# A change to a kernel

A Trainium2 kernel in Tile. Each change is traced through the code before it is run; then its result is given, and at the end why.

## The inputs

From the reference program:

~~~python
D_MODEL = 1024
BATCH = 1
SEQ = 512
DEPTH = 2
DEC_BATCH = 8
DEC_SEQ = 4
PAST_LEN = 4096
PAGE_SIZE = 128
D_PLE = 256
EPS = 1e-6
A_GROUPS = 4
D_A = D_MODEL // 2
A_CH = D_A // A_GROUPS
CHUNK = 128
D_B = D_MODEL // 2
CONV_W = 3
C_GROUPS = 4
D_C = D_MODEL // 2
C_CH = D_C // C_GROUPS
POOL_WINDOWS = (2, 4, 8, 16)
MAX_WIN = 16
N_BRANCH = 3
SPLITS = (D_A, 2 * D_A, 2 * D_A + D_B, 2 * D_A + 2 * D_B, 2 * D_A + 3 * D_B, 2 * D_A + 3 * D_B + D_C)
D_IN_TOTAL = 2 * D_A + 3 * D_B + D_C + N_BRANCH * D_MODEL
D_FF = 2816
kernel_name = 'hybrid_chunkmlp_conv_pool_decoder_step'
_drawn_inputs = setup_inputs
def setup_inputs(seed: int = 0) -> dict:
    key = jax.random.key(seed)
    ks = iter(jax.random.split(key, 48))
    def nrm(shape, scale):
        return jax.random.normal(next(ks), shape, jnp.float32) * scale
    def gain(shape):
        return 1.0 + nrm(shape, 0.05)
    L = DEPTH
    return {
        'x_prompt': nrm((BATCH, SEQ, D_MODEL), 1.0),
        'x_sample': nrm((DEC_BATCH, DEC_SEQ, D_MODEL), 1.0),
        'state_conv': nrm((L, DEC_BATCH, CONV_W - 1, D_B), 1.0),
        'state_pool': nrm((L, DEC_BATCH, MAX_WIN - 1, D_C), 1.0),
        'p_prompt': nrm((L, BATCH, SEQ, D_PLE), 1.0),
        'p_sample': nrm((L, DEC_BATCH, DEC_SEQ, D_PLE), 1.0),
        'g_ffn1': gain((L, D_MODEL)),
        'w_ffn1_up': nrm((L, D_MODEL, 2 * D_FF), D_MODEL ** -0.5),
        'w_ffn1_down': nrm((L, D_FF, D_MODEL), D_FF ** -0.5),
        'g_mix': gain((L, D_MODEL)),
        'w_in': nrm((L, D_MODEL, D_IN_TOTAL), D_MODEL ** -0.5),
        'a_ln_g': gain((L, D_A)),
        'a_ln_b': nrm((L, D_A), 0.02),
        'a_ws': nrm((L, A_GROUPS, CHUNK, CHUNK), 0.5 * CHUNK ** -0.5),
        'a_bs': 1.0 + nrm((L, A_GROUPS, CHUNK), 0.1),
        'a_out': nrm((L, D_A, D_MODEL), D_A ** -0.5),
        'b_conv': nrm((L, CONV_W, D_B), CONV_W ** -0.5),
        'b_out': nrm((L, D_B, D_MODEL), D_B ** -0.5),
        'c_w': nrm((L, C_GROUPS, C_CH, C_CH), C_CH ** -0.5),
        'c_scale': 1.0 + nrm((L, D_C), 0.1),
        'c_out': nrm((L, D_C, D_MODEL), D_C ** -0.5),
        'w_o': nrm((L, D_MODEL, D_MODEL), D_MODEL ** -0.5),
        'g_ffn2': gain((L, D_MODEL)),
        'w_ffn2_up': nrm((L, D_MODEL, 2 * D_FF), D_MODEL ** -0.5),
        'w_ffn2_down': nrm((L, D_FF, D_MODEL), D_FF ** -0.5),
        'g_ple': gain((L, D_MODEL)),
        'w_ple_gate': nrm((L, D_MODEL, D_MODEL), D_MODEL ** -0.5),
        'w_ple_proj': nrm((L, D_PLE, D_MODEL), D_PLE ** -0.5),
        'g_final': gain((D_MODEL,)),
    }
def setup_inputs(seed=0):
    import zlib
    import numpy as np
    out = dict(_drawn_inputs(seed))
    spreads = {}
    factors = {'a_ln_b': 2.895, 'g_ffn2': 2.754, 'g_ple': 20.954}
    for name, (base, spread) in spreads.items():
        noise = np.random.default_rng([zlib.crc32(name.encode()), seed]).standard_normal(out[name].shape)
        drawn = base * np.exp(spread * noise) if base else spread * noise
        out[name] = __import__('jax').numpy.asarray(drawn.astype(out[name].dtype))
    for name, factor in factors.items():
        out[name] = (out[name] * factor).astype(out[name].dtype)
    return out
~~~

## The kernel

This version passes the check below. Parts that the changes do not touch are left out, as marked.

~~~python
from collections import deque
import numpy as np
import concourse.bass as bass
import concourse.tile as tile
from concourse import mybir
F32 = mybir.dt.float32
F32R = mybir.dt.float32r
AF = mybir.ActivationFunctionType
ALU = mybir.AluOpType
PSUM = bass.MemoryType.PSUM
P = 128
L = 2
D = 1024
KD = D // P
SEQ = 512
NS = 8
TS = 4
T = SEQ + NS * TS
HT = T // 2
# ... lines 20 to 24 left out
EPS = 1e-6
# ... lines 26 to 34 left out
LOADS = 9
USE_MERGE = 57
AHEAD = 4
MAX_AHEAD = 24
EXTRA = 0, 2, 0, 2, 0, 2, 2, 0
# ... lines 40 to 47 stand in the diff
PB_CS = PB_GF + KD
PB_CW = PB_CS + L * G
PB_IC = PB_CW + L * 3 * G
PB_N = PB_IC + LB
SI_C = G * NS * CB
# ... lines 53 to 59 left out
Z_U, Z_V, Z_B, Z_C, Z_XB, Z_XC, Z_G = 0, 4, 8, 12, 16, 20, 24
PRODUCTS = (("W21", "B11"), ("R2", "T3"), ("R3", "T2"), ("W22", "B21"), ("R1", "T1"), ("W12", "T4"), ("R4", "B22"))
N_WEIGHTS = L * (2 * (D * 2 * DFF + DFF * D) + D * 48 * P + 3 * SEQ * D + G * P * P + 2 * D * D + NPLE * P * D)
def _places(seq):
    places = []
    off = 0
    for i, (kind, spec) in enumerate(seq):
# ... lines 67 to 69 left out
        places.append((at, u0))
# ... lines 71 to 80 left out
class Inputs:
    def __init__(self, gain):
        self.gain = gain
        self.sets, self.tiles, self.sl, self.zs, self.fs = [], [], [], [], []
class Kern:
    def __init__(self, nc, ins, outs, sb, pp, plan=None):
        self.nc, self.ins, self.outs = nc, ins, outs
        self.sb = sb
        self.dry = plan is None
# ... lines 90 to 92 left out
        self.keep = False
        self.extra = 0
        self.names = 0
        self.free = deque(range(NSLOT))
        self.owner = {}
# ... lines 98 to 108 stand in the diff
        self.mv = self.mk([P, 5, 8], "mv")
        self.cst = self.mk([P, NS * (CB + TS)], "cst")
        self.cso = self.mk([P, SO_CN], "cso")
        self.u = -1
        self.cur = None
# ... lines 114 to 118 left out
        self.later = []
# ... lines 120 to 124 left out
    def mk(self, shape, name, dt=F32):
        return self.sb.tile(shape, dt, tag=name, name=name)
    def slot(self, dt=F32, shape=(P, T)):
        self.used += 1
        if self.dry:
            self.use[-1] = max(self.use[-1], self.used)
            return NULL, 0
        return self.alloc(dt, shape)
    def alloc(self, dt, shape=(P, T)):
        i = self.free.popleft()
        self.names += 1
        return self.sb.tile(list(shape), dt, tag=f"s{i}", name=f"s{i}_{self.names}"), i
    def drop(self, *slots):
        self.used -= len(slots)
        if not self.dry:
            self.release(slots)
# ... lines 141 to 149 stand in the diff
        for f in due:
            f()
        self.bg_credit += len(self.bg) / self.bg_ticks
        self.bg_ticks = max(1, self.bg_ticks - 1)
        while self.bg and self.bg_credit > 0:
# ... lines 155 to 160 left out
    def flush(self):
        while self.bg or self.later:
            while self.bg:
                self.bg.popleft()()
            self.tick()
# ... lines 166 to 180 left out
    def load(self, u):
# ... lines 182 to 187 left out
        elif w in ("W12", "W21", "W22"):
            t = self.new_raw(w, u0, 1 if w == "W12" else 2)
            dma(out=t, in_=src(("W11", "W12", "W21", "W22").index(w), 4))
        if w in ("R3", "R2"):
# ... lines 192 to 194 left out
            self.nc.gpsimd.dma_start(out=t, in_=src(1 if w == "R1" else 2, 4), accum_op=ALU.add)
    def split_add(self, u):
        w, _, u0 = self.weight(u)
# ... lines 198 to 202 left out
    def split_hi(self, u):
        w, _, u0 = self.weight(u)
        self.ops[u] = a, b = self.alloc(F32R), self.alloc(F32R)
        self.nc.scalar.activation(a[0][:, :UC], self.read_raw(w, u0), AF.Copy)
    def split_lo(self, u):
        w, _, u0 = self.weight(u)
# ... lines 209 to 217 left out
    def unit(self, entry):
# ... lines 219 to 221 left out
        if self.dry:
            self.seq.append(entry)
            self.use.append(self.used)
            return NULL, NULL
        self.release(self.held)
        to = self.u + AHEAD
        for v in range(self.n_st[3], self.n_st[3] + (self.extra if entry[0] == "P" else 0)):
            if to < v <= self.u + MAX_AHEAD and self.fits(v + 1):
                to = v
        for i, d in ((3, 0), (2, 1), (1, 2), (0, 2 + LOADS)):
            while self.n_st[i] <= min(to + d, len(self.seq) - 1):
# ... lines 233 to 235 left out
        return tuple(t[0][:, :UC] for t in pair)
# ... lines 237 to 251 left out
    def mm3(self, ps, w, xs, first, last):
        wh, wl = w
        xh, xl = xs
        for i, (a, b) in enumerate(((wl, xh), (wh, xh), (wh, xl))):
            for h in range(2):
                bh = b[h] if isinstance(b, tuple) else b[:, h * HT:(h + 1) * HT]
                self.nc.tensor.matmul(ps[:, h, :HT], a, bh,
                                      start=first and i == 0, stop=last and i == 2)
    def gemm(self, outs, kouter=False, hooks=()):
        pst = self.bank(len(outs))
        hooks = dict(hooks)
        n = 0
        if kouter:
            order = [(k, i) for k in range(len(outs[0][3])) for i in range(len(outs))]
        else:
            order = [(k, i) for i, o in enumerate(outs) for k in range(len(o[3]))]
        for k, i in order:
            name, l, m, xs, k0 = outs[i]
            self.mm3(pst[i], self.take(name, l, k0 + k, m), xs[k], k == 0, k == len(xs) - 1)
# ... lines 271 to 276 stand in the diff
        xh, xl = xs
        for i, (a, b) in enumerate(((wl, xh), (wh, xh), (wh, xl))):
            self.nc.tensor.matmul(ps, a, b, start=first and i == 0, stop=last and i == 2, skip_group_check=go_on)
    def s_unit(self, i, name, l, m1, m2):
        assert self.left == 0
        return self.unit(("S", (i, name, l, m1, m2)))
    @staticmethod
    def pv(ps):
        return ps[:, :, :HT]
    @staticmethod
    def v2(ap):
        return ap.rearrange("p (h c) -> p h c", h=2)
    def split_to(self, src, hi, lo, scale=None):
        nc = self.nc
        if scale is None:
            nc.scalar.activation(hi, src, AF.Copy)
            nc.vector.tensor_sub(lo, src, hi.bitcast(F32))
        else:
            nc.scalar.activation(hi, src, AF.Copy, scale=scale)
            nc.vector.scalar_tensor_tensor(lo, src, scale, hi.bitcast(F32), op0=ALU.mult, op1=ALU.subtract)
    def rpair(self):
        return self.slot(F32R), self.slot(F32R)
    def split_new(self, src, scale=None):
        a, b = self.rpair()
        hi, lo = a[0][:, :], b[0][:, :]
        self.split_to(src, hi, lo, scale)
        return (hi, lo), (a, b)
    def split_later(self, t_, aps, sls, wait=0):
        nc = self.nc
        a, b = self.rpair()
        hi, lo, src = a[0][:, :], b[0][:, :], t_[0][:, :]
        aps.append((hi, lo))
        sls.extend((a, b))
        def first():
            nc.scalar.activation(hi, src, AF.Copy)
        def fin():
            nc.vector.tensor_sub(lo, src, hi.bitcast(F32))
            self.drop(t_)
        if wait:
            self.later.append((wait, first))
        else:
            first()
        self.later.append((wait + 1, fin))
    def gain(self, l, which, m):
        o = (l * 4 + which) * KD + m
        return self.par[:, o:o + 1]
# ... lines 323 to 346 left out
    def s_inputs(self, gain, full):
        nc = self.nc
        h1, h2 = slice(0, HT), slice(HT, T)
        inp = Inputs(gain)
        sets, tiles, sl, zs = inp.sets, inp.tiles, inp.sl, inp.zs
        def steps(q):
# ... lines 353 to 366 left out
            def hi_b():
# ... lines 368 to 373 left out
                else:
# ... lines 375 to 378 left out
                    tiles.append(((a[0][:, h1], z[:, h1]), (a[1][:, h1], z[:, h2])))
                st["b"].append((E2[:, :], b[0][:, :], b[1][:, :], g2))
                tiles.append((b[0][:, :], b[1][:, :]))
                for src, hi, lo, g in st["b"]:
                    nc.scalar.activation(hi, src, AF.Copy, scale=g)
                st["a"] = a
                for n, t, h in (("B11", a, h1), ("B21", b, h1), ("B22", b, h2)):
                    sets[q][n] = (t[0][:, h], t[1][:, h])
            def lo_b():
                for src, hi, lo, g in st["b"]:
                    if full:
                        nc.vector.tensor_sub(lo, src, hi.bitcast(F32))
                    else:
                        nc.vector.scalar_tensor_tensor(lo, src, g, hi.bitcast(F32), op0=ALU.mult, op1=ALU.subtract)
            def sums():
                A, E = (e[0] for e in st["e"])
                st["t"] = self.slot()
                B = st["t"][0]
                nc.vector.tensor_sub(B[:, h2], A[:, h2], E[:, h2])
                nc.vector.tensor_sub(B[:, h1], B[:, h2], A[:, h1])
                nc.vector.tensor_sub(A[:, h1], A[:, h1], A[:, h2])
                nc.vector.tensor_add(A[:, h2], E[:, h1], B[:, h1])
                self.drop(st["e"][1])
            def hi_t():
                A, B = st["e"][0][0], st["t"][0]
                c = own(*self.rpair())
                if full:
                    d = own(*self.rpair())
                    t1, t4 = ((d[0][:, h], d[1][:, h]) for h in (h1, h2))
                    st["h"] = ((A[:, :], d[0][:, :], d[1][:, :]), (B[:, :], c[0][:, :], c[1][:, :]))
                else:
                    a, d = st["a"], own(self.slot(F32R))
                    t1, t4 = (a[0][:, h2], a[1][:, h2]), (d[0][:, h1], d[1][:, h2])
                    st["h"] = ((A[:, h1], *t1), (B[:, :], c[0][:, :], c[1][:, :]), (A[:, h2], *t4))
                for src, hi, lo in st["h"]:
                    nc.scalar.activation(hi, src, AF.Copy)
                sets[q].update(T1=t1, T2=(c[0][:, h1], c[1][:, h1]), T3=(c[0][:, h2], c[1][:, h2]), T4=t4)
            def lo_t():
                for src, hi, lo in st["h"]:
                    nc.vector.tensor_sub(lo, src, hi.bitcast(F32))
                self.drop(st["e"][0], st["t"])
# ... lines 420 to 422 left out
        inp.fs = [steps(q) for q in range(KD // 2)]
        return inp
    @staticmethod
    def skew(fs, lo, hi):
        n = len(fs)
# ... lines 428 to 437 stand in the diff
        nc.vector.tensor_mul(r, r, t)
    def tok(self, i):
        return slice(i * P, min((i + 1) * P, T))
    def rms_sum(self, ps, i0=0, i1=5):
        nc = self.nc
# ... lines 443 to 451 stand in the diff
            nc.vector.tensor_scalar_mul(self.diag[0][:, w], self.ident[:, P - (w.stop - w.start):], self.cols[:, 16 + i:17 + i])
    def rms_bc(self, ps, i0=0, i1=5):
        nc = self.nc
        for i in range(i0, i1):
            w = self.tok(i)
            o = ps[:, 0, w] if i < 4 else ps[:, 1, :T - SEQ]
            nc.tensor.matmul(o, self.ones[:, :], self.diag[0][:, w], start=True, stop=True)
        a, b = i0 * P, min(i1 * P, SEQ)
        nc.scalar.activation(self.rstd[:, a:b], ps[:, 0, a:b], AF.Copy)
# ... lines 461 to 520 stand in the diff
        t_, o_ = self.slot(), self.slot()
        t, o = t_[0], o_[0]
        a, b = self.rpair()
        hi, lo = a[0][:, :], b[0][:, :]
        hs.append((hi, lo))
        hsl.extend((a, b))
        def dz():
            nc.scalar.activation(t[:, :], t[:, :], AF.Silu)
        def d1():
            nc.vector.tensor_mul(o[:, :], o[:, :], t[:, :])
        def d2():
            nc.scalar.activation(hi, o[:, :], AF.Copy)
        def d3():
            nc.vector.tensor_sub(lo, o[:, :], hi.bitcast(F32))
            self.drop(t_, o_)
        def d0():
# ... lines 537 to 564 stand in the diff
        up, dn = f"w_ffn{which}_up", f"w_ffn{which}_down"
        plain = N_PLAIN if self.start else 1
        def down(m, hs, hsl, j0, last=False):
            pst = self.gemm([(dn, l, m, hs, j0), (dn, l, m + 1, hs, j0)], kouter=last and m == 0)
            for i in range(2):
                xm = self.v2(self.x[m + i][:, :])
                nc.vector.scalar_tensor_tensor(xm, self.pv(pst[i]), 0.5, xm, op0=ALU.mult, op1=ALU.add)
            if last:
# ... lines 573 to 575 left out
            if m == KD - 2:
                self.drop(*hsl)
        todo = deque()
        j0 = 0
        for n in FF_PARTS:
            hs, hsl = [], []
            items = len(todo)
            for i in range(n):
# ... lines 584 to 592 stand in the diff
            j0 += n
        self.flush()
        self.drop(*inp.sl)
        self.extra = EXTRA[1]
        while todo:
            down(*todo.popleft(), last=True)
    def layer_consts(self, l):
        nc = self.nc
        q = nc.gpsimd
        nc.sync.dma_start(out=self.wst[:, :, :], in_=self.ins["wst"][l])
        nc.sync.dma_start(out=self.wsd[:, :, :], in_=self.ins["wsd"][l])
        q.affine_select(self.wst[:, :, :], self.wst[:, :, :], pattern=[[0, G], [1, P]],
# ... lines 605 to 613 left out
    def to_seq(self, ps, buf, sbuf, lb):
        nc = self.nc
        r = self.rstd
        n1 = SEQ - HT
        sv = self.nt(sbuf, lb + TS)
        parts = ((buf[:, lb:lb + HT], ps[:, 0, :HT], r[:, :HT]),
                 (buf[:, lb + HT:lb + SEQ], ps[:, 1, :n1], r[:, HT:SEQ]),
                 (sv[:, :, lb:], self.nt(ps[:, 1, n1:HT], TS), self.nt(r[:, SEQ:], TS)))
        for o, i, f in parts:
            nc.vector.tensor_mul(o, i, f)
        return sv
    def mix(self, l, inp, nxt):
        nc = self.nc
        xg, xs = inp.tiles, inp.sl
        st_in = self.slot()
        nc.gpsimd.dma_start(out=st_in[0][:, :SI_N], in_=self.ins["st_in"][l])
        full = self.s_inputs(inp.gain, True)
        sets, xr, sl = full.sets, full.tiles, full.sl
        steps = self.skew(full.fs, 0, 3) + self.skew(full.fs, 3, 6)
        def W(z):
# ... lines 634 to 643 stand in the diff
            c, x = c_[0], x_[0]
            sv = self.nt(self.cst[:, :], CB + TS)
            xp, xs_ = (z_[0][:, :SEQ], self.nt(z_[0][:, SEQ:T], TS)) if z_ else (x[:, CB:CCOLS], sv[:, :, CB:])
            ys = self.nt(c[:, SEQ:T], TS)
            conv[j] = c_
            def tap(k):
                return self.par[:, PB_CW + (l * 3 + k) * G + j:PB_CW + (l * 3 + k) * G + j + 1]
            def product():
                nc.vector.memset(x[:, :CB], 0.0)
                nc.vector.tensor_mul(x[:, CB:CCOLS], xp, c[:, :SEQ])
                nc.vector.tensor_mul(sv[:, :, CB:], xs_, self.nt(c[:, SEQ:T], TS))
                if z_:
                    self.drop(z_)
            def first_tap():
                nc.scalar.activation(c[:, :SEQ], x[:, 0:SEQ], AF.Copy, scale=tap(0))
                nc.scalar.activation(ys, sv[:, :, 0:TS], AF.Copy, scale=tap(0))
                nc.scalar.activation(self.cso[:, SO_CP + j * CB:SO_CP + (j + 1) * CB], x[:, CCOLS - CB:CCOLS], AF.Copy)
                o = SO_CS + j * NS * CB
                nc.scalar.activation(self.nt(self.cso[:, o:o + NS * CB], CB), sv[:, :, TS:], AF.Copy)
            def other_taps():
                for k in (1, 2):
                    nc.vector.scalar_tensor_tensor(c[:, :SEQ], x[:, k:k + SEQ], tap(k), c[:, :SEQ], op0=ALU.mult, op1=ALU.add)
                    nc.vector.scalar_tensor_tensor(ys, sv[:, :, k:k + TS], tap(k), ys, op0=ALU.mult, op1=ALU.add)
                self.drop(x_)
            product()
            self.later += [(1, first_tap), (2, other_taps)]
        def conv_state(j):
            sv = self.nt(self.cst[:, :], CB + TS)
            o = j * NS * CB
            nc.scalar.activation(sv[:, :, :CB], self.nt(st_in[0][:, o:o + NS * CB], CB), AF.Copy)
        def conv_x(j, ps):
            x_ = self.slot()
            self.to_seq(ps, x_[0], self.cst[:, :], CB)
            conv_state(j)
            return x_
        def gate_b(j, b_):
            b = b_[0]
            nc.vector.tensor_mul(b[:, :], b[:, :], conv[j][0][:, :])
# ... lines 682 to 688 stand in the diff
            nc.gpsimd.dma_start(out=t[0][:, :SEQ], in_=self.ins[name][l:l + 1, :].partition_broadcast(P))
            return t
        rows = [row("a_ln_g"), row("a_ln_b")]
        vslots = [self.ps[(self.psi + i) % 4] for i in (0, 3, 1)]
        self.psi += 2
        vb = [vslots[i // 2][:, i % 2, :] for i in range(5)]
        self.extra = EXTRA[3]
        vs = [self.slot() for _ in range(5)]
        vt = [s[0] for s in vs]
        mv = self.mv
        def v_in(i):
            nc.scalar.activation(vt[i][:, :SEQ], vb[i], AF.Gelu_apprx_tanh, scale=self.cols[:, 16 + i:17 + i])
        def v_sums(i):
            nc.vector.bn_stats(mv[:, i, 2:8], vt[i][:, :SEQ])
            nc.vector.bn_aggr(mv[:, i, 0:2], mv[:, i, 2:8])
# ... lines 704 to 710 stand in the diff
            nc.vector.tensor_mul(t, t, rows[0][0][:, :SEQ])
        def v_bias(i):
            t = vt[i][:, :SEQ]
            nc.vector.tensor_add(t, t, rows[1][0][:, :SEQ])
            if i == 4:
                nc.gpsimd.dma_start(out=self.outs["cv"][l], in_=vt[4][P - NS * TS:, :SEQ])
                self.drop(rows[0], rows[1])
        def v_mm(k, w, i):
# ... lines 719 to 721 left out
            for q, (a, b) in enumerate(((xh, wl), (xh, wh), (xl, wh))):
                nc.tensor.matmul(vb[i], a[:, t0:t0 + P], b, start=(k == 0 and q == 0), stop=(k == KD - 1 and q == 2))
        for k in range(KD - 1):
            w = self.take("w_in", l, k, Z_V, 4)
            for i in range(5):
                v_mm(k, w, i)
        w = self.take("w_in", l, KD - 1, Z_V, 4)
        for i in (0, 2, 4, 1, 3):
            v_mm(KD - 1, w, i)
# ... lines 731 to 733 left out
        self.drop(*xs)
        for j in range(1, G):
            c_, z_ = pair(Z_C + j, Z_XB + j)
            conv_state(j)
            conv_in(j, c_, self.slot(), z_)
        for j in range(0, G, 2):
            for i, b_ in enumerate(pair(Z_B + j, Z_B + j + 1)):
                gate_b(j + i, b_)
        macc, merged, merged_s = [], [], []
        def merge(m):
            a, b = self.rpair()
            hi, lo, src = a[0][:, :], b[0][:, :], macc[m][0][:, :]
            merged.append((hi, lo))
            merged_s.extend((a, b))
            def fin():
                nc.vector.tensor_sub(lo, src, hi.bitcast(F32))
                self.drop(macc[m])
            self.later += [(1, lambda: nc.scalar.activation(hi, src, AF.Copy)), (2, fin)]
        def gates(br, m):
            return pair(Z_G + br * KD + m, Z_G + br * KD + m + 1, AF.Sigmoid)
        def branch_out(br, m, ts, ys, wn):
            for i, t_ in enumerate(ts):
                t = t_[0]
                py, = self.gemm([(wn, l, m + i, ys, 0)])
                nc.vector.tensor_mul(self.v2(t[:, :]), self.pv(py), self.v2(t[:, :]))
# ... lines 759 to 771 left out
        def pool_in(j, z_, st):
# ... lines 773 to 776 left out
            nc.scalar.activation(buf[:, LB:PCOLS], z_[0][:, :SEQ], AF.Copy)
            nc.scalar.activation(sv[:, :, LB:], self.nt(z_[0][:, SEQ:T], TS), AF.Copy)
            self.drop(z_)
            o = SI_C + j * NS * LB
            nc.scalar.activation(sv[:, :, :LB], self.nt(st_in[0][:, o:o + NS * LB], LB), AF.Copy)
            nc.scalar.activation(po[:, SO_PP + j * LB:SO_PP + (j + 1) * LB], buf[:, PCOLS - LB:PCOLS], AF.Copy)
            o = SO_PS + j * NS * LB
            nc.scalar.activation(self.nt(po[:, o:o + NS * LB], LB), sv[:, :, TS:], AF.Copy)
        def pool_steps(j, z_):
# ... lines 786 to 799 left out
            def mean():
                cur, scur, _ = st["cur"]
                buf, out = st["sl"][0][0], st["tmp"][0][0]
                cs = self.nt(scur, LB + TS)
                nc.vector.scalar_tensor_tensor(out[:, :SEQ], cur[:, LB:PCOLS], 1.0 / win, buf[:, LB:PCOLS],
                                               op0=ALU.mult, op1=ALU.subtract)
                nc.vector.scalar_tensor_tensor(self.nt(out[:, SEQ:T], TS), cs[:, :, LB:], 1.0 / win,
                                               st["sv"][:, :, LB:], op0=ALU.mult, op1=ALU.subtract)
                h = win - 1
                nc.vector.tensor_mul(out[:, :h], cur[:, LB:LB + h], self.par[:, PB_IC:PB_IC + h])
                nc.vector.tensor_sub(out[:, :h], out[:, :h], buf[:, LB:LB + h])
                st["o"] = next(t for t in st["sl"] if t[0] is out)
                self.drop(*(t for t in st["sl"] if t is not st["o"]))
            return [begin] + [double] * (win.bit_length() - 1) + [mean, lambda: None, lambda: pool_out(j, st)]
        def pool_out(j, st):
            pooled[j], pooled_s[j] = [], []
            self.split_later(st["o"], pooled[j], pooled_s[j])
            if len(pooled) == G:
                nc.gpsimd.dma_start(out=self.outs["po"][l], in_=po[:, :SO_PN])
                self.drop(st_po, st_in)
        yc, yc_s = [], []
        def c_mix():
            for i, j in enumerate(reversed(range(G))):
# ... lines 823 to 829 stand in the diff
        def pool_pair(j):
            z1, z2 = pair(Z_XC + j, Z_XC + j + 1)
            return pool_steps(j + 1, z2) + pool_steps(j, z1)
        self.flush()
        self.background([lambda i=i: v_sums(i) for i in range(5)] + [v_stat] + [lambda i=i, f=f: f(i) for i in range(5) for f in (v_norm, v_bias)], 30)
        self.extra = EXTRA[4]
        for m in range(0, KD, 2):
# ... lines 837 to 839 left out
        self.drop(*yb_s)
        us = []
        def u_in(j):
            us.extend(pair(Z_U + j, Z_U + j + 1, AF.Gelu_apprx_tanh))
        ya, ya_s = [], []
        def spatial(g):
# ... lines 846 to 852 stand in the diff
            t = t_[0]
            bs = rows[0][0][:, gc]
            nc.vector.tensor_add(self.nt(t[:, :SEQ], P), self.nt(pm[:, 0, :], P), bs.unsqueeze(1).to_broadcast([P, 4, P]))
            nc.vector.tensor_add(self.nt(t[:, SEQ:T], TS), self.nt(pm[:, 1, :NS * TS], TS),
                                 bs[:, :TS].unsqueeze(1).to_broadcast([P, NS, TS]))
            nc.vector.tensor_mul(t[:, :], t[:, :], us[g][0][:, :])
            self.drop(us[g])
            self.split_later(t_, ya, ya_s, 2 + g % 2)
            if g == G - 1:
                self.drop(rows[0], *vs)
                if l + 1 < L:
                    self.layer_consts(l + 1)
        self.flush()
        rows[:] = [row("a_bs")]
        for g in range(0, G, 2):
            u_in(g)
            self.flush()
# ... lines 870 to 872 left out
        for m in range(0, KD, 2):
            nx = gates(0, m + 2) if m + 2 < KD else None
# ... lines 875 to 880 left out
        self.drop(*ya_s)
        ts = gates(2, 0)
        self.flush()
        c_mix()
        for m in range(0, KD, 2):
            nx = gates(2, m + 2) if m + 2 < KD else None
            branch_out(2, m, ts, yc, "c_out")
            ts = nx
        self.drop(*yc_s)
        self.drop(*sl)
        for m in range(len(merged), KD):
            merge(m)
        self.flush()
        self.extra = EXTRA[5]
        for m in range(0, KD, 2):
            pst = self.gemm([("w_o", l, m, merged, 0), ("w_o", l, m + 1, merged, 0)], kouter=(m == 0))
            for i in range(2):
                xm = self.x[m + i]
                nc.vector.tensor_add(self.v2(xm[:, :]), self.pv(pst[i]), self.v2(xm[:, :]))
# ... lines 900 to 911 left out
    def ple(self, l, inp, nxt):
# ... lines 913 to 915 left out
        def gate(m, ps):
            t_ = self.scaled(ps)
            nc.scalar.activation(t_[0][:, :], t_[0][:, :], AF.Sigmoid)
            return t_
        def proj(m, t_):
            py, = self.gemm([("w_ple_proj", l, m, pp, 0)])
            t = t_[0]
            nc.vector.tensor_mul(self.v2(t[:, :]), self.pv(py), self.v2(t[:, :]))
            nc.vector.tensor_add(self.x[m][:, :], self.x[m][:, :], t[:, :])
            self.drop(t_)
            self.next_in(nxt, (m,))
        def W(m):
            return ("w_ple_gate", l, m, xg, 0)
# ... lines 929 to 931 left out
        self.flush()
        ts = [gate(m, ps) for m, ps in ((0, p0), (1, p1), (2, p2))]
        for m in range(3):
            proj(m, ts[m])
        for m in range(3, KD):
            ps, = self.gemm([W(m)])
            proj(m, gate(m, ps))
        self.drop(*xs)
        self.drop(*pp_s)
    def ple_last(self, l, inp):
        nc = self.nc
        xg = inp.tiles
        pp, _ = self.pp_in
# ... lines 945 to 947 left out
        parts = ((0, 2), (2, 5))
        rms = {}
        def span(h):
            return slice(parts[h][0] * P, min(parts[h][1] * P, T))
        def mm(ps, w, xs, c, first, last):
            for i, (a, b) in enumerate(((w[1], xs[0]), (w[0], xs[0]), (w[0], xs[1]))):
                nc.tensor.matmul(ps, a, b[:, c], start=first and i == 0, stop=last and i == 2)
        def acc_mm(h, store, name, m, xs):
            pst, = self.bank(1)
            c = span(h)
            ps = pst[:, 0, :c.stop - c.start]
# ... lines 959 to 963 left out
        def gate(h, m, ps=None):
            c = span(h)
            if ps is None:
                ps = acc_mm(h, wg, "w_ple_gate", m, xg)
            t_ = ts[h, m] = self.slot()
            t = t_[0][:, c]
            nc.vector.tensor_mul(t, ps, self.rstd[:, c])
            nc.scalar.activation(t, t, AF.Sigmoid)
        def proj(h, m):
            c = span(h)
            ps = acc_mm(h, wp, "w_ple_proj", m, pp)
            t_ = ts.pop((h, m))
            t, x = t_[0][:, c], self.x[m][:, c]
            nc.vector.tensor_mul(t, ps, t)
            nc.vector.tensor_add(x, x, t)
            if m == 0:
# ... lines 980 to 992 stand in the diff
            nc.vector.scalar_tensor_tensor(t[0][:, c], self.x[m][:, c], self.par[:, PB_GF + m:PB_GF + m + 1],
                                           self.rstd[:, c], op0=ALU.mult, op1=ALU.mult)
            (nc.scalar if m % 2 else nc.sync).dma_start(out=self.outs["yT"][m][:, c], in_=t[0][:, c])
            self.drop(t)
        c = span(0)
        pst = self.bank(2)
        ps4 = [pst[i // 2][:, i % 2, :c.stop - c.start] for i in range(4)]
        hooks = dict(zip(LAST_AT, (f for _, f in self.rms_hooks())))
        for n in range(4 * KD):
            k, i = divmod(n, 4)
            wg[k, i] = self.take("w_ple_gate", l, k, i)
            mm(ps4[i], wg[k, i], xg[k], c, k == 0, k == KD - 1)
            if n in hooks:
                hooks[n]()
        self.flush()
        for m in range(4):
            gate(0, m, ps4[m])
        for m in range(KD):
            proj(0, m)
            if m + 4 < KD:
                gate(0, m + 4)
        gate(1, 0)
# ... lines 1015 to 1030 stand in the diff
        nc = self.nc
# ... lines 1032 to 1037 stand in the diff
        for k in range(KD):
            if k in (0, 3, 5, 7) and not self.dry:
                self.stage(0)
            (nc.scalar if k % 2 else nc.sync).dma_start(out=self.x[k][:, :], in_=self.ins["xT"][k])
        inp = self.s_inputs(gain(0, GN_FFN1), False)
        for q in range(KD // 2):
            if not self.dry:
                self.stage(3)
            for f in inp.fs[q][:2]:
# ... lines 1047 to 1052 stand in the diff
            self.ffn(l, 1, inp, mix_in)
            self.mix(l, mix_in, ffn2_in)
            self.ffn(l, 2, ffn2_in, ple_in, lambda: self.ple_inputs(l))
            if l + 1 < L:
                inp = self.s_inputs(gain(l + 1, GN_FFN1), False)
                self.ple(l, ple_in, inp)
# ... lines 1059 to 1064 left out
def _layout(inputs, seq):
# ... lines 1066 to 1071 left out
    parts = []
    for kind, spec in seq:
        if kind == "P":
            part = [block(*s) for s in spec]
        elif spec[0] == 0:
            _, name, l, m1, m2 = spec
            part = [block(name, l, 2 * q + i, m) for m in (m1, m2) for i in range(2) for q in range(KD // 2)]
        else:
            continue
        parts.append(np.concatenate(part, 1).ravel())
    wts = np.concatenate(parts)
    tok = np.concatenate([a["x_prompt"].reshape(SEQ, D), a["x_sample"].reshape(NS * TS, D)], 0)
    xT = np.ascontiguousarray(tok.T).reshape(KD, P, T)
    p = np.concatenate([a["p_prompt"].reshape(L, SEQ, -1), a["p_sample"].reshape(L, NS * TS, -1)], 1)
    pT = np.ascontiguousarray(p.transpose(0, 2, 1)).reshape(L, NPLE, P, T)
    gn = np.stack([a["g_ffn1"], a["g_mix"], a["g_ffn2"], a["g_ple"]], 1)
    par = np.concatenate([
        gn.reshape(L * 4 * KD, P).T,
        a["g_final"].reshape(KD, P).T,
        a["c_scale"].reshape(L * G, P).T,
        a["b_conv"].reshape(L * 3 * G, P).T,
# ... lines 1093 to 1097 left out
    wst = ws.transpose(0, 3, 1, 2)
# ... lines 1099 to 1109 left out
_OUT = {"yT": (KD, P, T), "co": (L, P, SO_CN), "po": (L, P, SO_PN), "cv": (L, NS * TS, SEQ)}
def kernel(**inputs):
# ... lines 1112 to 1116 left out
    outs = {n: nc.dram_tensor(f"out_{n}", s, F32, kind="ExternalOutput").ap() for n, s in _OUT.items()}
    with tile.TileContext(nc) as tc:
        with tc.tile_pool(name="sb", bufs=1) as sb, tc.tile_pool(name="pp", bufs=1, space=PSUM) as pp:
# ... lines 1120 to 1134 left out
~~~

## The check

Each version is built for the chip and then run in the instruction-level simulator with its race detector on. The run must end, and the outputs must be finite and agree with the reference within bounds. A version can fail by a data race, a semaphore race, a deadlock, NaN or inf, wrong values, a read of memory that it has not written, or a refusal by the build. The simulator fills memory that was never written with NaN and refuses most reads of bytes that still belong to an earlier tile. Tile gives a tile its slot at its first write; tiles of one tag take their slots in the order in which the code first writes them, while other ready work may be reordered; a deadlock over slots is found when the kernel is built. The race detector takes semaphore waits and drains, with what follows from them, as order. Queue order serves between TensorE's matmuls and transposes, except in the row-tile case below; on another engine it does not order a compute instruction's write after an earlier compute instruction's read, whatever the distance. It also counts as data races, when nothing orders them, two engines on one PSUM bank and 32-partition quadrant, reads included; two matmuls from different row tiles of one tiling mode into one bank and quadrant; and two Pool instructions in which different Q7 cores both read or both write the same 16 partitions, the cores being counted from each operand's start partition. A wait on an engine's compute instruction covers its earlier compute instructions. Most reads of SBUF or PSUM bytes last written under another tensor's name are refused, padding included.

## Change 1, to the kernel above

~~~diff
--- before.py
+++ after.py
@@ -40,8 +40,10 @@
 N_PLAIN = 4
 RMS_AT = 7, 14
 V_TICKS = 9
-RMS_AT0 = 8, 1
-LAST_AT = 12, 26
+WARM = 14
+NORM_AT = 5, 11
+RMS_AT0 = 6, 3
+LAST_AT = 8, 19
 TOK0 = T - P
 GN_FFN1, GN_MIX, GN_FFN2, GN_PLE = range(4)
 PB_GF = L * 4 * KD
@@ -98,11 +100,14 @@
         self.x = [self.mk([P, T], f"x{i}") for i in range(KD)]
         self.ps = [pp.tile([P, 2, 512], F32, tag=f"ps{i}", name=f"ps{i}") for i in range(4)]
         self.psi = 0
+        self.written = set()
         self.rstd = self.mk([P, T], "rstd")
         self.acc = self.mk([P, T], "acc")
         self.cols = self.mk([P, 40], "cols")
         self.ident = self.mk([P, P], "ident")
         self.ones = self.mk([P, P], "ones")
+        self.ones_r = self.mk([P, P], "ones_r", F32R)
+        self.eps = self.mk([P, 1], "eps")
         self.par = self.mk([P, PB_N], "par")
         self.wst = self.mk([P, G, P], "wst")
         self.wsd = self.mk([P, G, NS * TS], "wsd")
@@ -141,9 +146,12 @@
     def release(self, slots):
         self.free.extend(s[1] for s in slots)
     def bank(self, n=2):
-        t = [self.ps[(self.psi + i) % 4] for i in range(n)]
+        t = [(self.psi + i) % 4 for i in range(n)]
         self.psi += n
-        return t
+        self.written -= {(i, h) for i in t for h in range(2)}
+        return [self.ps[i] for i in t]
+    def all_written(self, pst, halves=(0, 1)):
+        self.written |= {(i, h) for i, t in enumerate(self.ps) for h in halves if any(t is p for p in pst)}
     def tick(self):
         due = [f for n, f in self.later if n <= 1]
         self.later = [(n - 1, f) for n, f in self.later if n > 1]
@@ -271,6 +279,7 @@
             n += 1
             if n in hooks:
                 hooks[n]()
+        self.all_written(pst)
         return pst
     def mm_s(self, ps, w, xs, q, first, last, go_on=False):
         wh, wl = (a[:, q * P:(q + 1) * P] for a in w)
@@ -428,10 +437,9 @@
         return [fs[d - i + lo][i] for d in range(n + hi - lo) for i in range(lo, hi) if 0 <= d - i + lo < n]
     def tok0(self, i):
         return i * P if i < 4 else TOK0
-    def inv_sqrt(self, v, s, r, t):
-        nc = self.nc
-        nc.scalar.activation(s, v, AF.Sqrt)
-        nc.vector.reciprocal(r, s)
+    def inv_sqrt(self, v, r, t):
+        nc = self.nc
+        nc.scalar.activation(r, v, AF.Abs_reciprocal_sqrt)
         nc.vector.tensor_mul(t, r, r)
         nc.vector.tensor_mul(t, t, v)
         nc.vector.tensor_scalar(t, t, -0.5, 1.5, op0=ALU.mult, op1=ALU.add)
@@ -443,9 +451,9 @@
         for i in range(i0, i1):
             t0 = self.tok0(i)
             nc.tensor.matmul(ps[:, i:i + 1], self.acc[:, t0:t0 + P], self.ones[:, 0:1], start=True, stop=True)
-        v, s, r, t = (self.cols[:, o + i0:o + i1] for o in (0, 8, 16, 24))
+        v, r, t = (self.cols[:, o + i0:o + i1] for o in (0, 16, 24))
         nc.vector.tensor_scalar(v, ps[:, i0:i1], 1.0 / D, EPS, op0=ALU.mult, op1=ALU.add)
-        self.inv_sqrt(v, s, r, t)
+        self.inv_sqrt(v, r, t)
         self.diag = self.slot()
         for i in range(i0, i1):
             w = self.tok(i)
@@ -461,60 +469,92 @@
         if i1 == 5:
             nc.scalar.activation(self.rstd[:, SEQ:], ps[:, 1, :T - SEQ], AF.Copy)
         self.drop(self.diag)
-    def rms_hooks(self, then=None):
+    def norm_split(self, c=slice(0, T)):
+        a, b = self.rpair()
+        self.split_to(self.acc[:, c], a[0][:, c], b[0][:, c])
+        return a, b
+    def norm_sum(self, split, outs, stop=True):
+        for ps, c in outs:
+            for i, t in enumerate(split):
+                self.nc.tensor.matmul(ps, self.ones_r[:, :], t[0][:, c], start=i == 0, stop=i == 1 and stop)
+        if stop:
+            self.drop(*split)
+    def norm_scale(self, ps, view=lambda ap: ap, c=slice(0, T)):
+        nc = self.nc
+        v_, u_ = self.slot(), self.slot()
+        v, u, r = (view(t[:, c]) for t in (v_[0], u_[0], self.rstd))
+        nc.scalar.activation(r, ps, AF.Abs_reciprocal_sqrt, bias=self.eps[:, :], scale=1.0 / D)
+        nc.vector.tensor_scalar(v, ps, -0.5 / D, -0.5 * EPS, op0=ALU.mult, op1=ALU.add)
+        nc.scalar.activation(u, r, AF.Square)
+        nc.vector.tensor_mul(u, u, v)
+        nc.vector.scalar_tensor_tensor(r, u, 1.5, r, op0=ALU.add, op1=ALU.mult)
+        self.drop(v_, u_)
+    def rms_hooks(self, then=None, cols=False):
         st = {}
         start, self.start = self.start, False
         def first():
             st["ps"], = self.bank(1)
-            self.rms_sum(st["ps"][:, 0, :])
+            if cols:
+                self.rms_sum(st["ps"][:, 0, :])
+            else:
+                st["split"] = self.norm_split()
             if start:
                 self.later.append((RMS_AT0[1], second))
         def second():
-            self.rms_bc(st["ps"])
+            if cols:
+                self.rms_bc(st["ps"])
+            else:
+                ps = st["ps"]
+                self.norm_sum(st["split"], [(ps[:, h, :HT], slice(h * HT, (h + 1) * HT)) for h in range(2)])
+                self.all_written((ps,))
+                self.norm_scale(self.pv(ps), self.v2)
             if then:
                 self.background(*then)
         if start:
             self.later.append((RMS_AT0[0], first))
             return ()
-        return tuple(zip(RMS_AT, (first, second)))
+        return tuple(zip(RMS_AT if cols else NORM_AT, (first, second)))
     def scaled(self, ps):
         t = self.slot()
         self.nc.vector.tensor_mul(self.v2(t[0][:, :]), self.pv(ps), self.v2(self.rstd[:, :]))
         return t
-    def ring_bank(self):
+    def ring_bank(self, seed=None):
         n = self.psi
         self.psi += 1
-        return self.ps[n % 4][:, n // 4 % 2, :]
-    def s_pair(self, name, l, m1, m2, sets, s1, s2, last=None):
+        key = n % 4, n // 4 % 2
+        ps = self.ps[n % 4][:, n // 4 % 2, :HT]
+        if seed is not None and key not in self.written:
+            self.nc.tensor.matmul(ps, self.ones_r[:, :], seed, start=True, stop=True)
+        self.written.add(key)
+        return ps
+    def s_pair(self, name, l, m1, m2, sets, s1, s2, out):
         nc = self.nc
         h1, h2 = slice(0, HT), slice(HT, T)
         a, b = s1[0], s2[0]
-        X, Y, Z, V = (self.ring_bank()[:, :HT] for _ in range(4))
+        seed = sets[0]["B11"][0]
+        X, Y, Z, V = (self.ring_bank(f) for f in (None, None, seed, seed))
         self.psi += 1
         bank = {"W21": X, "R2": Y, "R3": X, "W22": Z, "R1": X, "W12": V, "R4": X}
         for i, (w, x) in enumerate(PRODUCTS):
             bk = bank[w]
             wt = self.s_unit(i, name, l, m1, m2)
-            new = w in ("W21", "R2", "W22", "W12")
+            new = w in ("W21", "R2")
             for q, xs in enumerate(sets):
                 self.mm_s(bk, wt, xs[x], q, new and q == 0, q == len(sets) - 1, not new)
             if w == "W21":
-                nc.scalar.activation(b[:, h1], X, AF.Copy)
+                nc.scalar.activation(Z, X, AF.Copy)
             elif w == "R3":
                 nc.scalar.activation(a[:, h2], X, AF.Copy)
-                nc.vector.tensor_sub(a[:, h1], Y, a[:, h2])
+                nc.vector.tensor_sub(V, Y, a[:, h2])
             elif w == "W22":
-                nc.vector.tensor_add(b[:, h1], Z, b[:, h1])
+                out(b, h1, Z)
             elif w == "R1":
                 nc.scalar.activation(b[:, h2], X, AF.Copy)
                 nc.vector.tensor_sub(a[:, h2], Y, b[:, h2])
             elif w == "W12":
-                nc.vector.tensor_add(a[:, h1], V, a[:, h1])
+                out(a, h1, V)
             elif w == "R4":
-                if last:
-                    last(b[:, h2], X)
-                else:
-                    nc.scalar.activation(b[:, h2], X, AF.Copy)
+                out(b, h2, X)
             self.tick()
     def ff_group(self, up, l, j, inp, first, plain, hs, hsl):
         nc = self.nc
@@ -537,28 +577,35 @@
             nc.vector.tensor_mul(t[:, :], t[:, :], self.rstd[:, :])
         def dr():
             nc.vector.tensor_mul(o[:, :], o[:, :], self.rstd[:, :])
-        if plain:
+        if plain > 0:
             start = self.start
             xg = inp.tiles
             pg, pu = self.gemm([(up, l, j, xg, 0), (up, l, NFF + j, xg, 0)], kouter=first,
                                hooks=self.rms_hooks() if first else ())
+            if plain == 1:
+                self.flush()
             def s0():
                 nc.scalar.activation(self.v2(t[:, :]), self.pv(pg), AF.Copy)
                 nc.scalar.activation(self.v2(o[:, :]), self.pv(pu), AF.Copy)
             def e0():
                 nc.vector.tensor_mul(self.v2(t[:, :]), self.pv(pg), self.v2(self.rstd[:, :]))
             def e1():
-                nc.vector.tensor_mul(self.v2(o[:, :]), self.pv(pu), self.v2(t[:, :]))
+                nc.vector.tensor_mul(self.v2(o[:, :]), self.pv(pu), self.v2(self.rstd[:, :]))
             if start:
                 fin = (s0,) + (None,) * (sum(RMS_AT0) - 5) + (d0, dz, d1, dr, d2, d3)
+            elif plain > 1:
+                fin = (e0, e1, dz, None, d1, d2, d3)
             else:
-                fin = (e0, dz, e1, dr, d2, d3)
+                e0()
+                e1()
+                fin = (None, None, dz, None, d1, d2, d3)
         else:
             r = self.rstd
             self.s_pair(up, l, NFF + j, j, inp.sets, o_, t_,
-                        lambda out, ps: nc.vector.tensor_mul(out, ps, r[:, HT:]))
-            nc.vector.tensor_mul(t[:, :HT], t[:, :HT], r[:, :HT])
-            fin = (dz, dr, d1, d2, d3)
+                        lambda to, h, ps: nc.vector.tensor_mul(to[:, h], ps, r[:, h]))
+            def dr2():
+                nc.vector.tensor_mul(o[:, HT:], o[:, HT:], r[:, HT:])
+            fin = (dz, dr2, d1, d2, d3)
         self.later += [(1 + i, f) for i, f in enumerate(fin) if f]
     def ffn(self, l, which, inp, nxt, tail=None):
         nc = self.nc
@@ -584,9 +631,8 @@
                 j = j0 + i
                 self.extra = EXTRA[0] if j < plain else EXTRA[7]
                 if j == plain:
-                    self.flush()
                     self.drop(*inp.zs)
-                self.ff_group(up, l, j, inp, j == 0, j < plain, hs, hsl)
+                self.ff_group(up, l, j, inp, j == 0, plain - j, hs, hsl)
                 while len(todo) > items * (n - 1 - i) // n:
                     down(*todo.popleft())
             todo.extend((m, hs, hsl, j0) for m in range(0, KD, 2))
@@ -634,10 +680,10 @@
             return ("w_in", l, z, xg, 0)
         def pair(z1, z2, f=None):
             s1, s2 = self.slot(), self.slot()
-            self.s_pair("w_in", l, z1, z2, sets, s1, s2, (lambda out, ps: nc.scalar.activation(out, ps, f)) if f else None)
+            self.s_pair("w_in", l, z1, z2, sets, s1, s2,
+                        lambda to, h, ps: nc.scalar.activation(to[:, h], ps, f or AF.Copy))
             if f:
-                nc.scalar.activation(s2[0][:, :HT], s2[0][:, :HT], f)
-                self.later.append((1, lambda: nc.scalar.activation(s1[0][:, :], s1[0][:, :], f)))
+                self.later.append((1, lambda: nc.scalar.activation(s1[0][:, HT:], s1[0][:, HT:], f)))
             return s1, s2
         yb, yb_s, conv = [], [], {}
         def conv_in(j, c_, x_, z_=None):
@@ -682,7 +728,7 @@
             self.drop(conv.pop(j))
             self.split_later(b_, yb, yb_s, 1)
         self.extra = EXTRA[2]
-        pc, px = self.gemm([W(Z_C), W(Z_XB)], kouter=True, hooks=self.rms_hooks(then=(steps, V_TICKS)))
+        pc, px = self.gemm([W(Z_C), W(Z_XB)], kouter=True, hooks=self.rms_hooks((steps, V_TICKS), True))
         conv_in(0, self.scaled(pc), conv_x(0, px))
         def row(name):
             t = self.slot()
@@ -704,7 +750,7 @@
         def v_stat():
             cv = mv[:, :, 2]
             nc.vector.tensor_scalar_add(cv, mv[:, :, 1], EPS)
-            self.inv_sqrt(cv, mv[:, :, 3], mv[:, :, 4], mv[:, :, 5])
+            self.inv_sqrt(cv, mv[:, :, 4], mv[:, :, 5])
         def v_norm(i):
             t = vt[i][:, :SEQ]
             nc.vector.tensor_scalar(t, t, mv[:, i, 0:1], mv[:, i, 4:5], op0=ALU.subtract, op1=ALU.mult)
@@ -823,7 +869,7 @@
                 pc, = self.gemm([("c_w", l, 0, pooled[j], j)])
                 t_ = self.slot()
                 o = PB_CS + l * G + j
-                nc.vector.tensor_scalar_mul(self.v2(t_[0][:, :]), self.pv(pc), self.par[:, o:o + 1])
+                nc.scalar.activation(self.v2(t_[0][:, :]), self.pv(pc), AF.Copy, scale=self.par[:, o:o + 1])
                 self.drop(*pooled_s[j])
                 self.split_later(t_, yc, yc_s, 1 + i)
             yc.reverse()
@@ -846,7 +892,9 @@
             pm, = self.bank(1)
             gc = slice(g * P, (g + 1) * P)
             for n in range(4):
-                nc.tensor.matmul(pm[:, 0, n * P:(n + 1) * P], vt[n][:, gc], self.wst[:, g, :], start=True, stop=True)
+                nc.tensor.matmul(pm[:, 0, n * P:(n + 1) * P], vt[n][:, gc], self.wst[:, g, :], start=n == 0, stop=True,
+                                 skip_group_check=n > 0)
+            self.all_written((pm,), (0,))
             s0 = P - NS * TS
             nc.tensor.matmul(pm[:, 1, :NS * TS], vt[4][s0:, gc], self.wsd[s0:, g, :], start=True, stop=True)
             t_ = self.slot()
@@ -980,13 +1028,21 @@
                 nc.scalar.activation(self.acc[:, c], x, AF.Square)
             else:
                 nc.scalar.activation(t, x, AF.Square)
+                if h == 1 and m == KD - 1:
+                    return t_
                 nc.vector.tensor_add(self.acc[:, c], self.acc[:, c], t)
             self.drop(t_)
-        def norm_sum(h):
-            rms[h], = self.bank(1)
-            self.rms_sum(rms[h][:, 0, :], *parts[h])
-        def norm_bc(h):
-            self.rms_bc(rms[h], *parts[h])
+        def norm_split(h):
+            rms[h] = self.norm_split(span(h))
+        def norm(h, last=None):
+            pst, = self.bank(1)
+            c = span(h)
+            ps = pst[:, 0, :c.stop - c.start]
+            self.norm_sum(rms[h], [(ps, c)], last is None)
+            if last:
+                nc.tensor.matmul(ps, self.ones[:, :], last[0][:, c], start=False, stop=True)
+                self.drop(*rms[h], last)
+            self.norm_scale(ps, c=c)
         def out(h, m):
             c = span(h)
             t = self.slot()
@@ -1015,16 +1071,17 @@
         for m in range(KD):
             if m + 1 < KD:
                 gate(1, m + 1)
+            if m == 0:
+                norm_split(0)
             if m == 1:
-                norm_sum(0)
-            if m == 2:
-                norm_bc(0)
-            proj(1, m)
+                norm(0)
+            last = proj(1, m)
+            if m == KD - 2:
+                norm_split(1)
             if 2 <= m < 6:
                 out(0, 2 * m - 4)
                 out(0, 2 * m - 3)
-        norm_sum(1)
-        norm_bc(1)
+        norm(1, last)
         for m in range(KD):
             out(1, m)
     def run(self):
@@ -1032,6 +1089,8 @@
         nc.gpsimd.memset(self.ones[:, :], 1.0)
         nc.gpsimd.affine_select(self.ident[:, :], self.ones[:, :], pattern=[[1, P]], compare_op=ALU.is_equal,
                                 fill=0.0, base=0, channel_multiplier=-1)
+        nc.gpsimd.memset(self.eps[:, :], EPS)
+        nc.vector.tensor_copy(self.ones_r[:, :], self.ones[:, :])
         def gain(l, which):
             return lambda m: self.gain(l, which, m)
         nc.scalar.dma_start(out=self.par[:, :], in_=self.ins["par"])
@@ -1047,6 +1106,9 @@
                 f()
         self.later += [(1 + k // 2, lambda k=k: self.sumsq(k)) for k in range(KD)]
         self.background([lambda: self.layer_consts(0)] + self.skew(inp.fs, 2, 6), UT * N_PLAIN - 1)
+        warm, = self.bank(1)
+        for _ in range(WARM):
+            nc.tensor.matmul(warm[:, 0, :P], self.ones[:, :], self.ones[:, :], start=True, stop=True)
         for l in range(L):
             mix_in, ple_in = Inputs(gain(l, GN_MIX)), Inputs(gain(l, GN_PLE))
             ffn2_in = self.s_inputs(gain(l, GN_FFN2), False)
~~~

### Trace

1. The hunks in order.
   - Constants: `WARM`, `NORM_AT = 5, 11`, `RMS_AT0 = 6, 3`, `LAST_AT = 8, 19`.
   - `__init__`: set `written`, SBUF `ones_r` (F32R) and `eps`.
   - `bank` removes keys; `all_written` adds them; `gemm` calls it.
   - `inv_sqrt` and `rms_sum`: one `Abs_reciprocal_sqrt`; columns 8.. unused.
   - New `norm_split`, `norm_sum`, `norm_scale`; `rms_hooks` gains `cols`.
   - `ring_bank` may seed; `s_pair` accumulates on engine-written Z and V.
   - `ff_group` and `ffn`: new `fin` lists, moved `flush`.
   - `pair`, mix hooks, `v_stat`, and `c_mix` on ScalarE.
   - `spatial`: start only at n=0.
   - `ple_last`: split norm with a last fp32 term.
   - `run`: `eps`, `ones_r`, warm matmuls in one bank.

2. New operands. `ones` is memset before `tensor_copy(ones_r, ones)`, which writes F32R under its own name. `eps` is memset by Pool and read as a [P,1] bias. Warm matmuls read `ones` and write `warm[:, 0, :P]`, which nobody reads; `bank(1)` leaves the key out of `written`. All are legal and written first.

3. Does `s_pair` still give the same sums? X starts with W21, and ScalarE copies X to Z. W22 now has start=False, so Z = W21 + W22, as the old `tensor_add` gave. R3 makes a[h2]=X and V = Y - a[h2], with one PSUM input and one SBUF input; W12 adds to V. R1 writes b[h2] and rewrites a[h2]; R4 hands X to `out(b, h2, X)`. The four results match the old ones.

4. Z and V are right only if the written bits of columns 0..271 are set, since the Trainium skill's PSUM page says ScalarE and VectorE writes leave the bits alone and a matmul without start adds only where a bit is set. Is `written` ever too optimistic? T=544 and HT=272.
   - X and Y: `new` on W21 and R2 clears the bank and sets 0..271, so their keys are true after the pair.
   - `gemm`: `mm3` covers both halves to HT, M=128; keys are added after the loop.
   - `bank()` removes both halves, so `rms_sum` (single columns), `rms_bc` and warm stay out.
   - `vslots` bypasses `bank()`, so old keys survive. `v_mm` starts at k=0 and writes all of `vb[i]`, 512 columns, so those bits are set again.
   - `spatial`: only half 0 is marked, while `pm[:, 1, :32]` stays unmarked and will be seeded.
   - Otherwise the seed matmul writes `ps` to HT with start=True.
   
   No unset column is left for a Z or V.

5. First pair by hand: with psi=n, X, Y, Z, V are tiles n..n+3 mod 4, and psi ends at n+5. A seed writes Z and V before W21, earlier than the old W22. Could an unread result lie there? In `ff_group` with `plain == 1`, `e0()` and `e1()` are now emitted directly after the gemm, before the next pair. `scaled` in `mix`, `down`, `branch_out` and `c_mix` read their banks at once. The `v_in` calls lie in left-out lines before the first pair that follows; nothing printed defers them. On the printed lines no pending bank is overwritten.

6. `spatial`: n=0 clears the bank's bits and sets 0..127; n=1, 2, 3 find theirs clear and overwrite, with M=128. If n=1 ran before n=0, stale data would be added. All four write one tile's bank from TensorE, and the check takes queue order there. At the end all 512 columns are set, which fits `all_written((pm,), (0,))`.

7. `ff_group` scaling. For a pair, s1=o and s2=t. `out` multiplies o[h1], t[h1] and t[h2] by r, and `dr2` does o[HT:]. `dz` takes t only, and `d1` comes after `dr2`. Every half is scaled exactly once. In plain groups both are scaled by `e0` and `e1`, and the old `dr` is gone from those lists. The start group keeps `d0` and `dr`.

8. Start timing. Four units per gemm of sixteen blocks: group 0 ticks 1–4, group 1 5–8. `first` is due at tick 6, appends `second` with 3, hence tick 9. Group 1's `e0` is appended after that and also due at tick 9, so it follows `second` in list order. Group 0's `d0` comes at 4+6=10. Banks: warm 0, group 0 1 and 2, group 1 3 and 0, norm 1, group 2 2 and 3. `s0` reads 1 and 2 at tick 5, before the norm uses 1. Group 2 reaches bank 3 only at its second output, after `e0`. Group 3 takes 0 and 1 after `e1` and `norm_scale`.

9. Is `acc` complete at the earlier `first`? `sumsq` runs at ticks 1..4 in `run`; its body is left out, and a follow-up of one tick lands at 5. In the other gemms a hook at 5 instead of 7 falls in the same unit of four blocks, so the same ticks have passed. `LAST_AT` 8 is in the third unit, still later than the second unit in which `ple` reads `acc`.

10. Moved flush. At `plain == 1` it drains the background, so `sets` is filled before j==plain; `drop(*inp.zs)` follows after the last plain gemm. The trailing `fin` touches only t, o and its own pair, so it may run during S units.

11. Norm maths. `norm_sum` gives the sum over partitions in every row from hi+lo. With r0 ≈ (s/D+eps)^-0.5 and v=-0.5(s/D+eps), r=(r0²v+1.5)r0 is one Newton step. The mix path keeps `cols=True`, because `v_in` reads `cols[:, 16+i]`. Whether the build accepts `Abs_reciprocal_sqrt`, the Trainium skill does not say; it cautions about `Rsqrt` and `Reciprocal`, and the step corrects a modest error.

12. `ple_last`. Span 1 is 256..544, 288 columns, one bank. `norm_split(1)` follows `proj(1, 6)`; `proj(1, 7)` returns its square without adding or dropping, and the fp32 matmul with start=False adds it. `norm(0)` writes `rstd[:, :256]` only, while `gate(1, m)` still reads 256 onwards. `drop(*rms[h], last)` comes after the last read. Each term is counted once.

13. Slots. `norm_scale` allocates two and drops them at once; `norm_split` holds a pair until `norm_sum`. The dry pass counts both; `NSLOT` is left out. Each reused tag is first written after its previous holder's last emitted read.

14. Weighing: the riskiest access is W22 and W12 accumulating on Z and V written by ScalarE and VectorE; `key not in self.written` with the seed, plus removal in `bank()`, closes it. What stays open is the left-out `sumsq` and `v_in` lines and the new activation function. The forecast is a pass.

Verdict before the run: it passes the check (chance of passing: 79 in 100).

### Result

The version passed the check.

## Why change 1 passed

A near version read memory that it had not written, or went out of bounds:

~~~text
RuntimeError: Attempt to read data for sbuf tensor rstd_75 (id: 14) accessed memory that's uninitialized
~~~

From that version to this one:

~~~diff
--- before.py
+++ after.py
@@ -593,6 +593,7 @@
                 nc.vector.tensor_mul(self.v2(o[:, :]), self.pv(pu), self.v2(self.rstd[:, :]))
             if start:
-                s0()
-                fin = (None,) * (sum(RMS_AT0) - 4) + (d0, dz, d1, dr, d2, d3)
+                fin = (s0,) + (None,) * (sum(RMS_AT0) - 5) + (d0, dz, d1, dr, d2, d3)
+            elif plain > 1:
+                fin = (e0, e1, dz, None, d1, d2, d3)
             else:
                 e0()
~~~

The place that could most easily break is the first FFN, where the first norm fills `rstd` late. `RMS_AT0 = 6, 3` makes `first` due at tick 6. It appends `second` with 3, so `norm_scale` first writes `rstd` at tick 9. With four ticks to a gemm, group 1's gemm ends at tick 8.

Group 1 is no longer a start group, because `rms_hooks` has cleared `self.start`. Here it takes `elif plain > 1:` and queues `fin = (e0, e1, dz, None, d1, d2, d3)`. Its `e0` is appended after `second` and is due at tick 9 too. `tick` keeps list order, so the write of `rstd` is emitted before the read.

The near version lacks that branch, so group 1 falls into the `else` and calls `e0()` directly after tick 8. That reads `self.v2(self.rstd[:, :])` before any instruction has written it. The message names `rstd_75` as uninitialized. It does not name the reader, which is likely this one.

Moving `s0` does not explain the message: `s0` does not read `rstd`, and `d0` comes at tick 10 in both versions. The deciding rule, in the message and the stated check, is that most reads of never-written memory are refused, this one of `rstd` among them. Tile orders a read only after writes already emitted.

The trace in hindsight. The forecast was right. Step 8 decided it: `second` at tick 9, group 1's `e0` appended later and due at the same tick, and `d0` at 4+6=10. The recount agrees, as do its banks: warm 0, group 0 on 1 and 2, group 1 on 3 and 0, norm 1, group 2 on 2 and 3. Step 14 ranked the seeded banks as riskiest rather than this order, which the near run shows to be fragile. Steps 5, 9 and 13 rested partly on left-out lines (`v_in` calls, `sumsq`, `NSLOT`), and step 8 took the four units, and so four ticks, per gemm from unprinted code. The pass settles, for the simulator, that the build accepts `Abs_reciprocal_sqrt` and that those doubts cause no failure there. Chip behaviour was not run.

To carry over. When a change makes a norm late and moves its readers between direct calls and a tick queue, count the tick of the first write and of each reader. Where they tie, check which was appended first.
